# A change to a kernel

A Trainium2 kernel in raw Bass. Each change is traced through the code before it is run; then its result is given, and at the end why.

## The inputs

From the reference program:

~~~python
D_MODEL = 1024
BATCH = 1
SEQ = 1024
DEPTH = 2
DEC_BATCH = 8
DEC_SEQ = 8
PAST_LEN = 1024
PAGE_SIZE = 128
HEAD_DIM = 64
A_HEADS = 16
A_KV_HEADS = 4
A_GROUP = A_HEADS // A_KV_HEADS
A_WINDOW = 128
A_Q_W = A_HEADS * HEAD_DIM
A_KV_W = A_KV_HEADS * HEAD_DIM
A_QKV_WIDTH = A_Q_W + 2 * A_KV_W
B_SLOTS = 8
B_PATTERNS = ((128, 1), (512, 4), (2048, 16))
B_N_GROUPS = len(B_PATTERNS)
B_HEADS = B_N_GROUPS * B_SLOTS
B_MAX_WINDOW = max(w for w, _ in B_PATTERNS)
D_FF = -(-8 * D_MODEL // (3 * 256)) * 256
N_A_LAYERS = DEPTH // 2
N_B_LAYERS = DEPTH - N_A_LAYERS
BLOCK = 128
EPS = 1e-6
NEG = -1e30
kernel_name = 'yoco_swa_sink_dilated_decode_step'
_drawn_inputs = setup_inputs
def setup_inputs(seed: int = 0) -> dict:
    key = jax.random.key(seed)
    ks = jax.random.split(key, 18)
    wa = min(A_WINDOW, PAST_LEN)
    wb = min(B_MAX_WINDOW, PAST_LEN)
    def nrm(k, shape, scale=1.0):
        return scale * jax.random.normal(k, shape, jnp.float32)
    return {
        'x_prompt': nrm(ks[0], (BATCH, SEQ, D_MODEL)),
        'x_sample': nrm(ks[1], (DEC_BATCH, DEC_SEQ, D_MODEL)),
        'cache_a_k': nrm(ks[2], (N_A_LAYERS, DEC_BATCH, wa, A_KV_HEADS, HEAD_DIM)),
        'cache_a_v': nrm(ks[3], (N_A_LAYERS, DEC_BATCH, wa, A_KV_HEADS, HEAD_DIM)),
        'cache_b_k': nrm(ks[4], (DEC_BATCH, wb, B_SLOTS, HEAD_DIM)),
        'cache_b_v': nrm(ks[5], (DEC_BATCH, wb, B_SLOTS, HEAD_DIM)),
        'g_attn': 1.0 + nrm(ks[6], (DEPTH, D_MODEL), 0.05),
        'g_ffn': 1.0 + nrm(ks[7], (DEPTH, D_MODEL), 0.05),
        'w_qkv_a': nrm(ks[8], (N_A_LAYERS, D_MODEL, A_QKV_WIDTH), D_MODEL ** -0.5),
        'sinks_a': nrm(ks[9], (N_A_LAYERS, A_HEADS), 0.5),
        'w_o_a': nrm(ks[10], (N_A_LAYERS, A_Q_W, D_MODEL), A_Q_W ** -0.5),
        'g_kv': 1.0 + nrm(ks[11], (D_MODEL,), 0.05),
        'w_kv_s': nrm(ks[12], (D_MODEL, 2 * B_SLOTS * HEAD_DIM), D_MODEL ** -0.5),
        'w_q_b': nrm(ks[13], (N_B_LAYERS, D_MODEL, B_HEADS * HEAD_DIM), D_MODEL ** -0.5),
        'w_o_b': nrm(ks[14], (N_B_LAYERS, B_SLOTS * HEAD_DIM, D_MODEL), (B_SLOTS * HEAD_DIM) ** -0.5),
        'w_gate_up': nrm(ks[15], (DEPTH, D_MODEL, 2 * D_FF), D_MODEL ** -0.5),
        'w_down': nrm(ks[16], (DEPTH, D_FF, D_MODEL), D_FF ** -0.5),
        'g_final': 1.0 + nrm(ks[17], (D_MODEL,), 0.05),
    }
def setup_inputs(seed=0):
    import zlib
    import numpy as np
    out = dict(_drawn_inputs(seed))
    spreads = {}
    factors = {}
    for name, (base, spread) in spreads.items():
        noise = np.random.default_rng([zlib.crc32(name.encode()), seed]).standard_normal(out[name].shape)
        drawn = base * np.exp(spread * noise) if base else spread * noise
        out[name] = __import__('jax').numpy.asarray(drawn.astype(out[name].dtype))
    for name, factor in factors.items():
        out[name] = (out[name] * factor).astype(out[name].dtype)
    return out
~~~

## The kernel

This version passes the check below. Parts that the changes do not touch are left out, as marked.

~~~python
import numpy as np
import concourse.bass as bass
from concourse import mybir
from concourse.alu_op_type import AluOpType as ALU
F32 = mybir.dt.float32
F32R = mybir.dt.float32r
ACT = mybir.ActivationFunctionType
P = 128
DM = 1024
SEQ = 1024
NEWB, NEWT = 8, 8
NEW = NEWB * NEWT
TOK = SEQ + NEW
KT = DM // P
HD = 64
A_HEADS, A_KV, A_GRP = 16, 4, 4
B_SLOTS = 8
PATTERNS = ((128, 1), (512, 4), (2048, 16))
NG = len(PATTERNS)
# ... lines 20 to 27 left out
MT = -(-TOK // P)
# ... lines 29 to 46 left out
        self.first, self.groups, self.count, self.depth, self.order = {}, {}, {}, {}, []
# ... lines 48 to 59 left out
        at = self.order.index(name) + 1
# ... lines 61 to 64 left out
def program(nc, t):
    from contextlib import ExitStack
    ctx = ExitStack()
    with ctx:
        base = [16512]
        def at(name, shape, off, dt=F32):
            return nc.alloc_sbuf_tensor_at(name, shape, dt, offset=off)
        def take(nbytes):
            off = base[0]
# ... lines 74 to 78 left out
        XH = at("XH", [P, KT * TOK + 64], o_xh, F32R)
# ... lines 80 to 84 left out
        IDN = at("IDN", [P, P], take(512))
# ... lines 86 to 93 left out
        SM = at("SM", [P, 96], take(384))
        R = base[0]
        assert R + 80000 <= 229344, R
        HH = at("HH", [P, FCH[0] * TOK], R, F32R)
        HL = at("HL", [P, FCH[0] * TOK], R + FCH[0] * W4, F32R)
        GT = at("GT", [P, TOK], R + 52224)
        HT = at("HT", [P, TOK], R + 56576)
        SQ = at("SQ", [P, 2, TOK], R + 60928)
        RB = at("RB", [P, TOK], R + 71680)
        SQS = at("SQS", [P, MT * P], R + 76032)
        YT = at("YT", [P, KT, TOK], R)
        QA = at("QA", [P, 8 * SEQ], R)
        KA = at("KA", [P, 2 * TOK], R + 32768)
        VA = at("VA", [P, MT, 256], R + 41472)
# ... lines 108 to 114 stand in the diff
        KCA = at("KCA", [P, NEWB, 2, P], R)
        VCA = at("VCA", [P, NEWB, 256], R + 8192)
        PSA = at("PSA", [P, NEWB, 192], R + 16384)
        PTA = at("PTA", [P, NEWB, P], R + 22528)
        PTN = at("PTN", [P, NEWB, P], R + 26624)
        TSA = at("TSA", [P, P + 120], R + 30720)
        QB = at("QB", [P, 12 * SEQ], R)
        KB = at("KB", [P, 4 * SEQ], R + 49152)
        QNB = at("QNB", [P, 12, NEW], R + 65536)
        KNB = at("KNB", [P, 4, NEW], R + 68608)
        VNB = at("VNB", [P, 512], R + 69632)
        VST = at("VST", [P, MT, 512], R)
        VG = [at("VG0", [P, 8, 512], o_xh), at("VG1", [P, 8, 512], o_xh + 16384)]
        KP = [at("KP4", [P, 4 * SEQ], o_xl), at("KP16", [P, 4 * SEQ], o_xl + 16384)]
        TAB = [at("TAB1", [P, 8, 256], o_raw), at("TAB4", [P, 8, 256], R), at("TAB16", [P, 8, P], R + 8192)]
        UST = [at("UST0", [P, UROW], o_xh + 32768), at("UST1", [P, UROW], o_xl + 32768)]
        KC = at("KC", [P, 2, 4, KEPT], R + 12288)
        VC = at("VC", [P, 2, 6, 512], R + 36864)
        SQN = at("SQN", [P, NG, 4, 32], o_xl)
        TSB = at("TSB", [P, R16 + R4 + R1], o_xl + 1536)
        TSN = at("TSN", [P, NG, NEW], R + 79872)
        TSW = at("TSW", [P, NG, 120], o_xl + 6144)
# ... lines 137 to 139 left out
        OS = at("OS", [P, P], o_xl + 34400)
        PNB = at("PNB", [P, KEPT + NEW], o_xl + 23968)
        MG = [at("MG0", [P, NG, UROW], o_xl + 27296), at("MG1", [P, NG, UROW], R)]
# ... lines 143 to 149 stand in the diff
            turn mg0 mg1 m_min m_d m_w m_sum m_c m_add m_om m_tr m_hi m_lo rows_out copies""".split()
        S = {n: ctx.enter_context(nc.semaphore("s_" + n)) for n in names}
        xin = [ctx.enter_context(nc.semaphore(f"s_xin{k}")) for k in range(KT)]
        block = ctx.enter_context(nc.Block())
# ... lines 154 to 159 stand in the diff
            if hi - lo == 1:
                body(lo)
            elif hi > lo:
                with eng.Fori(lo, hi, 1) as i:
                    body(i)
        def groups_done(eng, name):
            for j in range(2):
                eng.wait_ge(S[f"free{j}"], PLAN.groups[name] + PLAN.count[name] // 2)
        def keys_of(b):
            w = t["bk_in"]
            w = w[b] if isinstance(b, int) else w[ds(b, 1)].rearrange("b f k -> (b f) k")
            return w.rearrange("(c p) k -> p c k", p=P)[:, :, 0:KEPT]
        def values_of(b):
            w = t["bv_in"]
            w = w[b] if isinstance(b, int) else w[ds(b, 1)].rearrange("b k d -> (b k) d")
# ... lines 175 to 181 left out
        def store_u(sp, body0, dst, g, lo=0, hi=4):
            def body(b):
                for h in range(2):
                    sp.wait_ge(S[f"onorm{h}"], 8 + body0 + b + 1)
                    d = dst[b, h] if isinstance(b, int) else dst[ds(b, 1), h]
                    if g == 2:
                        for r in range(2):
                            dd = d[r] if isinstance(b, int) else d[:, r].rearrange("b i d -> (b i) d")
                            sp.dma_start(dd, UST[h][64 * r:64 * r + 64, :]).then_inc(S[f"ust{h}"], 16)
                    else:
                        dd = d if isinstance(b, int) else d.rearrange("b p d -> (b p) d")
                        sp.dma_start(dd, UST[h][:]).then_inc(S[f"ust{h}"], 16)
            loop(sp, lo, hi, body)
        def store_q(n, j, r):
            q = QB[:, n * SEQ:(n + 1) * SEQ].rearrange("p (r i) -> p r i", r=r)
            for c, w in ((0, 384), (1, 384), (2, 256)):
                src = PS[:, 3 * j + c, 0:w].rearrange("p (i r) -> p r i", r=r)
                rb = RB[:, 384 * c:384 * c + w].rearrange("p (i r) -> p r i", r=r)
                nc.vector.tensor_tensor(q[:, :, 384 * c // r:(384 * c + w) // r], src, rb, ALU.mult)
            nc.vector.tensor_tensor(QNB[:, n, :], PS[:, 3 * j + 2, 256:320], RB[:, SEQ:TOK], ALU.mult).then_inc(S[f"free{j}"], 1)
        def widths_b(g):
            if g == 0:
                return lambda u, first: P if first and u < 4 else 256
            if g == 1:
                return lambda u, first: P if u < 4 else 256
            return lambda u, first: P
        def v_phase(eng, s, which, dst, is_act):
            for m in range(0 if is_act else 1, MT, 2):
# ... lines 210 to 213 left out
                if is_act:
                    nc.scalar.activation(dst(m), PS[:, m % 6, 0:256], ACT.Copy, scale=RST[:, m:m + 1]).then_inc(S["vev_act"], 1)
                else:
                    nc.vector.tensor_scalar(dst(m), PS[:, m % 6, 0:256], RST[:, m:m + 1], None, ALU.mult).then_inc(S["vev_dve"], 1)
# ... lines 218 to 222 left out
        def _(sp):
            def slab(s, j, nk, src):
# ... lines 225 to 227 left out
                sp.dma_start(RAW[:, j, 0:nk * P], src).then_inc(S[f"raw{j}"], 16)
            def slabs(name, w, skip=0):
                s0, n, nk = PLAN.first[name], PLAN.count[name], PLAN.depth[name]
                def pair(i):
                    for j in range(2):
                        src = w[2 * i + j] if isinstance(i, int) else w[ds(2 * i + j, 1)].rearrange("a p n -> (a p) n")
                        slab(s0 + 2 * i + j, j, nk, src)
                loop(sp, skip, n // 2, pair)
# ... lines 236 to 239 left out
            sp.dma_start(IDN[:], t["ident"]).then_inc(S["const"], 16)
            slabs("vA", t["w_vA"])
            sp.wait_ge(S["sqs"], KT)
# ... lines 243 to 249 stand in the diff
            sp.dma_start(TSA[:], t["tabSA"]).then_inc(S["tsa"], 16)
            sp.dma_start(SINKS[:, 0:1], t["sinkS"]).then_inc(S["tsa"], 16)
            slabs("oA", t["w_oA"])
# ... lines 253 to 258 left out
            slabs("qB", t["w_qB"])
            sp.wait_ge(S["wl"], PLAN.end("qB"))
            sp.dma_start(TAB[0][:], t["tabB1"]).then_inc(S["tab1"], 16)
            sp.wait_ge(S["slab"], PLAN.end("qB"))
            sp.wait_ge(S["vst_out"], 32)
            vrow = t["bv"]
            sp.dma_start(VG[0][:], vrow[0:SEQ].rearrange("(n p) d -> p n d", p=P)).then_inc(S["vg0"], 16)
            v4 = vrow[0:SEQ].rearrange("(c p r) d -> r p c d", r=4, p=P)
            for r in range(4):
# ... lines 268 to 274 stand in the diff
            sp.wait_ge(S["pv"], 64 + 32)
            v16 = vrow[0:SEQ].rearrange("(i n r) d -> r i n d", r=2, n=8)
# ... lines 277 to 283 stand in the diff
            sp.dma_start(VC[:, 1], values_of(1)).then_inc(S["vc1"], 16)
            sp.dma_start(TSB[:], t["tabSB"]).then_inc(S["tsb"], 16)
# ... lines 286 to 296 stand in the diff
            def merge_load(b, j):
                src = t["u"][:, ds(b * P, P), :].rearrange("g p d -> p g d")
                sp.dma_start(MG[j][:], src).then_inc(S[f"mg{j}"], 16)
# ... lines 300 to 310 left out
            loop(sp, 1, 4, sample_loads)
# ... lines 312 to 330 left out
        def _(pool):
# ... lines 332 to 335 left out
            def scale(name, gain, lo=0, hi=None):
# ... lines 337 to 342 left out
                        g = GAIN[:, gain * KT:(gain + 1) * KT].unsqueeze(2).to_broadcast([P, KT, P])
                        nc.gpsimd.tensor_tensor(w, w, g, ALU.mult).then_inc(S["scaled"], 1)
                loop(pool, lo, n // 2 if hi is None else hi, pair)
# ... lines 346 to 364 stand in the diff
            pool.wait_ge(S["vev_act"], 5)
            pool.wait_ge(S["vev_dve"], 4)
# ... lines 367 to 377 stand in the diff
            scale("vB", 2)
            scale("qB", 3, 0, 1)
            groups_done(pool, "kB")
            pool.dma_start(t["bkT"], KB[:]).then_inc(S["rows_out"], 16)
            pool.dma_start(t["bkN"], KNB[:]).then_inc(S["rows_out"], 16)
            pool.wait_ge(S["vev_act"], 15)
            pool.wait_ge(S["vev_dve"], 12)
# ... lines 385 to 416 stand in the diff
                if not first:
                    pool.wait_ge(S["sb_s"], b)
                if merged is not None:
                    pool.wait_ge(S["m_om"], merged)
                for kk in range(2):
                    src = QNB[64 * kk:64 * kk + 64, :, ds(b * NEWT, NEWT)]
                    dst = SQN[64 * kk:64 * kk + 64, :, :, 8 * kk:8 * kk + 8].rearrange("p g a n -> p (g a) n")
                    nc.gpsimd.tensor_copy(dst, src).then_inc(S["sb_stage"], 1)
            def merge(b, j, staged):
                pool.wait_ge(S["sb_stage"], 2 * staged)
                pool.wait_ge(S["m_c"], b + 1)
                c = SM[:, 64:88].unsqueeze(2).to_broadcast([P, 24, HD])
                for g in range(NG):
# ... lines 430 to 458 left out
        def _(act):
            def split_hi(name, x, j):
# ... lines 461 to 467 left out
                nc.scalar.copy(WH[:, j, 0:nk * P], RAW[:, j, 0:nk * P]).then_inc(S["wh"], 1)
# ... lines 469 to 483 left out
            def squares(norm, k, j):
# ... lines 485 to 487 left out
                nc.scalar.activation(SQ[:, j, :], XT[:, ds(k * TOK, TOK)], ACT.Square).then_inc(S["sq"], 1)
            def high(k):
                nc.scalar.copy(XH[:, ds(k * TOK, TOK)], XT[:, ds(k * TOK, TOK)]).then_inc(S["xh"], 1)
# ... lines 491 to 517 left out
            def attention(units0, n_bodies, peel, widths, finish):
                def exp_unit(i, u, w):
                    U = units0 + 8 * i + u
                    act.wait_ge(S["ttr"], U + 1)
                    for kk in range(2):
                        h = 2 * u + kk
                        ins = nc.scalar.activation(SB[:, u % 4, kk, 0:w], SB[:, u % 4, kk, 0:w], ACT.Exp,
                                                   bias=SM[:, h:h + 1], scale=-1.0, accum_out=SM[:, 16 + h:17 + h])
                    ins.then_inc(S["exp"], 1)
                def evac(i, u, w):
                    U = units0 + 8 * i + u
                    act.wait_ge(S["tr"], U + 1)
                    if not (isinstance(U, int) and U < 2):
                        act.wait_ge(S["pv"], U - 1)
                    nc.scalar.copy(PT[:, 1, 0:2 * w], PS[:, 3, 0:2 * w]).then_inc(S["pev1"], 1)
                def body(i, prev, cur=True, first=False, prev_first=False):
                    for st in range(8):
                        if cur:
                            exp_unit(i, st, widths(st, first))
                        v = (st - LAG) % 8
                        if v % 2 == 1 and (st >= LAG and cur):
                            evac(i, v, widths(v, first))
                        if v % 2 == 1 and st < LAG and prev is not None:
                            evac(prev, v, widths(v, prev_first))
                        if finish:
                            finish(i, prev, st, cur)
                body(0, None, first=True)
                if peel:
                    body(1, 0, prev_first=True)
                loop(act, 1 + peel, n_bodies, lambda i: body(i, i - 1))
                body(n_bodies, n_bodies - 1, cur=False)
            def finish_a(i, prev, st, cur):
                def es(b, h):
                    act.wait_ge(S["dsink"], 2 * b + h + 1)
                    nc.scalar.activation(SM[:, 48 + 8 * h:56 + 8 * h], SM[:, 32 + 8 * h:40 + 8 * h], ACT.Exp).then_inc(S["esink"], 1)
# ... lines 553 to 559 stand in the diff
                    es(prev, 1)
                if st == 2 and prev is not None:
                    hi(prev, 0)
                if st == 6 and prev is not None:
                    hi(prev, 1)
            act.wait_ge(S["slab"], PLAN.end("qA"))
            attention(0, 8, 1, lambda u, first: P if first else 256, finish_a)
# ... lines 567 to 572 left out
            for q in range(2):
                act.wait_ge(S["sa_tr"], q + 1)
                nc.scalar.copy(PTA[:, 4 * q:4 * q + 4, :], PS[:, 2 + q, :].rearrange("p (b n) -> p b n", b=4)).then_inc(S["sa_evA"], 1)
            for a in range(2):
                act.wait_ge(S["sa_pv"], a + 1)
                for kk in range(2):
                    src = PS[64 * kk:64 * kk + 64, 6 + a, :].rearrange("p (b k g i) -> p k g b i", b=8, k=2, g=4)[:, kk]
                    dst = XH[64 * kk:64 * kk + 64, 0:KT * TOK].rearrange("p (k n) -> p k n", k=KT)[:, 4 * a:4 * a + 4, SEQ:TOK]
                    nc.scalar.copy(dst.rearrange("p g (b i) -> p g b i", b=8), src).then_inc(S["sa_out"], 1)
# ... lines 582 to 591 left out
            act.wait_ge(S["pv"], 64)
# ... lines 593 to 597 left out
            def ffn(l):
                for c, nf in enumerate(FCH):
                    h0, fill0 = PLAN_H[l][c], PLAN.groups[f"gu{l}{c}"]
                    def evac_gu(i, j, s, h0=h0, fill0=fill0):
# ... lines 602 to 604 left out
                        else:
                            act.wait_ge(S["free1"], fill0 + i + 1)
                            nc.scalar.copy(HH[:, ds(i * TOK, TOK)], HT[:]).then_inc(S["hh"], 1)
# ... lines 608 to 627 left out
            act.wait_ge(S["slab"], PLAN.end("qB"))
# ... lines 629 to 637 left out
            def sample_keys(b):
# ... lines 639 to 641 left out
                nc.scalar.copy(PTS[:, 0:4, :], PS[:, 5, :].rearrange("p (c n) -> p c n", c=4)).then_inc(S["sb_evA"], 1)
            def sample_out(b):
# ... lines 644 to 646 left out
                nc.scalar.copy(OS[:], PS[:, 7, 0:P]).then_inc(S["sb_os"], 1)
                act.wait_ge(S["sb_otr"], b + 1)
                for kk in range(2):
                    src = PS[64 * kk:64 * kk + 64, 2, 0:P].rearrange("p (a n) -> p a n", a=4)[:, :, 8 * kk:8 * kk + 8]
                    dst = XH[64 * kk:64 * kk + 64, 0:4 * TOK].rearrange("p (k n) -> p k n", k=4)[:, :, ds(SEQ + b * NEWT, NEWT)]
                    nc.scalar.copy(dst, src).then_inc(S["sb_oh"], 1)
            def merge_out(b):
                act.wait_ge(S["m_tr"], b + 1)
                dst = XH[:, 0:4 * TOK].rearrange("p (k n) -> p k n", k=4)[:, :, ds(b * P, P)]
                nc.scalar.copy(dst, PS[:, 0, :].rearrange("p (k n) -> p k n", k=4)).then_inc(S["m_hi"], 1)
# ... lines 657 to 687 left out
        def _(dve):
# ... lines 689 to 710 left out
            def low(x, k, j=None):
                dve.wait_ge(S["xh"], KT * x + k + 1)
                nc.vector.tensor_tensor(XL[:, ds(k * TOK, TOK)], XT[:, ds(k * TOK, TOK)],
                                        XH[:, ds(k * TOK, TOK)].bitcast(F32), ALU.subtract).then_inc(S["xn"], 1)
# ... lines 715 to 742 left out
            def evac_kA(i, j, s):
                dve.wait_ge(S["slab"], s + 1)
                times_rms(KA[:, j * TOK:j * TOK + 768], j, 0, 768)
                times_rms(KA[:, j * TOK + 768:(j + 1) * TOK], j, 768, 320).then_inc(S[f"free{j}"], 1)
# ... lines 747 to 750 left out
            def evac_rows(dst, new):
                def evac(i, j, s):
                    dve.wait_ge(S["slab"], s + 1)
                    n = 2 * i + j
                    times_rms(dst[:, ds(n * SEQ, 768)], j, 0, 768)
                    times_rms(dst[:, ds(n * SEQ + 768, 256)], j, 768, 256)
                    times_rms(new[:, ds(n, 1), :].rearrange("p a n -> p (a n)"), j, SEQ, NEW).then_inc(S[f"free{j}"], 1)
                return evac
            t_phase("qA", evac_rows(QA, QNA), prefetch=False)
            def attention(units0, n_bodies, peel, widths, table, loaded, init, stats, stats_read, norm, extra):
                first_of_all = lambda i: i == 0 and units0 in (0, 64)
                def scores(i, u, w):
                    U = units0 + 8 * i + u
                    dve.wait_ge(S["score"], U + 1)
                    if not (isinstance(U, int) and U < 4):
                        dve.wait_ge(S["tr"], U - 3)
                    if u % 4 == 0 and not (isinstance(i, int) and first_of_all(i)):
                        dve.wait_ge(*stats_read(i, u // 4))
                    dve.wait_ge(S[loaded], 16)
                    dve.sem_inc(S["turn"], 1)
# ... lines 771 to 777 stand in the diff
                    U = units0 + 8 * i + u
                    dve.wait_ge(S["tr"], U + 1)
                    if not (isinstance(U, int) and U < 2):
                        dve.wait_ge(S["pv"], U - 1)
                    nc.vector.tensor_copy(PT[:, 0, 0:2 * w], PS[:, 2, 0:2 * w]).then_inc(S["pev0"], 1)
                def body(i, prev, cur=True, first=False, prev_first=False):
                    for st in range(8):
                        if cur:
                            scores(i, st, widths(st, first))
                        v = (st - LAG) % 8
                        if v % 2 == 0 and st >= LAG and cur:
                            evac(i, v, widths(v, first))
                        if v % 2 == 0 and st < LAG and prev is not None:
                            evac(prev, v, widths(v, prev_first))
                        if st == LAG + 4 and cur:
                            stats(i, 0)
                        if st == LAG and prev is not None:
                            stats(prev, 1)
                        if st == PV_LAG + 3 - 8 and prev is not None:
                            norm(prev, 0)
                        if st == PV_LAG + 7 - 8 and prev is not None:
                            norm(prev, 1)
                        if extra:
                            extra(i, prev, st, cur)
# ... lines 802 to 806 left out
            def stats_a(b, h):
                dve.wait_ge(S["esink"], 2 * b + h + 1)
                lo = 8 * h
                nc.vector.tensor_tensor(SM[:, 64 + lo:72 + lo], SM[:, 16 + lo:24 + lo], SM[:, 48 + lo:56 + lo], ALU.add).then_inc(S["rl"], 1)
                dve.wait_ge(S["rl"], 4 * b + 2 * h + 1)
                nc.vector.reciprocal(SM[:, 80 + lo:88 + lo], SM[:, 64 + lo:72 + lo]).then_inc(S["rl"], 1)
            def norm_a(b, h):
                lo = 8 * h
                dve.wait_ge(S["rl"], 4 * b + 2 * h + 2)
                dve.wait_ge(S["pv"], 8 * b + 4 * h + 4)
                if not (isinstance(b, int) and b == 0):
                    dve.wait_ge(S["otr"], 2 * b + h - 1)
                nc.vector.tensor_tensor(OSB[:, h, :].rearrange("p (a d) -> p a d", a=8),
                                        PS[:, 4 + h, :].rearrange("p (a d) -> p a d", a=8),
                                        SM[:, 80 + lo:88 + lo].unsqueeze(2).to_broadcast([P, 8, HD]),
                                        ALU.mult).then_inc(S[f"onorm{h}"], 1)
            def extra_a(i, prev, st, cur):
                def dsink(b, h):
                    lo = 8 * h
                    dve.wait_ge(S["ttr"], 8 * b + 4 * h + 4)
                    nc.vector.tensor_tensor(SM[:, 32 + lo:40 + lo], SM[:, lo:lo + 8], NSINK[:, lo:lo + 8],
                                            ALU.subtract).then_inc(S["dsink"], 1)
                def lo_part(b, h):
# ... lines 830 to 836 stand in the diff
                if st == 7 and cur:
                    dsink(i, 1)
                if st == 3 and prev is not None:
# ... lines 840 to 845 left out
            dve.wait_ge(S["slab"], PLAN.end("qA"))
            attention(0, 8, 1, lambda u, first: P if first else 256,
                      lambda u, kk, w: TABA[:, 2 * u + kk, 256 - w:256], "tabA", lambda h: NSINK[:, h:h + 1], stats_a,
                      lambda i, h: (S["rl"], 4 * i - 2 + 2 * h), norm_a, extra_a)
# ... lines 850 to 856 stand in the diff
            for b in range(NEWB):
                dve.wait_ge(S["sa_s"], b + 1)
                nc.vector.tensor_tensor_reduce(out=PSA[:, b, 0:P], in0=PS[:, b % 2, 0:P], in1=TSA[:, 0:P], scale=-SCALE,
# ... lines 860 to 876 left out
            for a in range(2):
                for kk in range(2):
                    dve.wait_ge(S["sa_out"], 2 * a + kk + 1)
                    src = PS[64 * kk:64 * kk + 64, 6 + a, :].rearrange("p (b k g i) -> p k g b i", b=8, k=2, g=4)[:, kk]
                    xh, xl = (X[64 * kk:64 * kk + 64, 0:KT * TOK].rearrange("p (k n) -> p k n", k=KT)[:, 4 * a:4 * a + 4, SEQ:TOK]
                              .rearrange("p g (b i) -> p g b i", b=8) for X in (XH, XL))
                    nc.vector.tensor_tensor(xl, src, xh.bitcast(F32), ALU.subtract).then_inc(S["sa_outlo"], 1)
# ... lines 884 to 909 left out
            dve.wait_ge(S["pv"], 64)
# ... lines 911 to 960 left out
            def stats_b(g):
                def stats(b, h):
                    n = 4 * g + b
                    dve.wait_ge(S["exp"], 64 + 8 * n + 4 * h + 4)
# ... lines 965 to 967 left out
                    nc.vector.tensor_copy(UST[h][:, 520:528], SM[:, 16 + 8 * h:24 + 8 * h]).then_inc(S["stat"], 1)
                return stats
            def norm_b(g):
                def norm(b, h):
                    dve.wait_ge(S["pv"], 64 + 32 * g + 8 * b + 4 * h + 4)
                    nc.vector.tensor_copy(UST[h][:, 0:512], PS[:, 4 + h, :]).then_inc(S[f"onorm{h}"], 1)
                return norm
            dve.wait_ge(S["slab"], PLAN.end("qB"))
# ... lines 976 to 983 left out
            def sample(b, j):
                nc.vector.tensor_copy(TSN[:], TSW[:, :, ds(56 - 8 * b, NEW)]).then_inc(S["sb_tab"], 1)
# ... lines 986 to 1001 left out
            def weights(b, j):
# ... lines 1003 to 1023 left out
                nc.vector.tensor_tensor(SM[:, 64:88].rearrange("p (g h) -> p g h", g=NG),
                                        SM[:, 40:64].rearrange("p (g h) -> p g h", g=NG),
                                        SM[:, 16:24].unsqueeze(1).to_broadcast([P, NG, 8]), ALU.mult).then_inc(S["m_c"], 1)
            def sums(b, j):
# ... lines 1028 to 1039 left out
                rl = SM[:, 9:10]
                nc.vector.tensor_scalar(PNB[:, 0:256], q[:, 0:256], rl, None, ALU.mult)
                nc.vector.tensor_scalar(PNB[:, 256:768], q[:, 512:1024], rl, None, ALU.mult)
                nc.vector.tensor_scalar(PNB[:, 768:832], q[:, 1152:1216], rl, None, ALU.mult).then_inc(S["sb_p"], 1)
# ... lines 1044 to 1049 left out
            def sample_out(b):
                for kk in range(2):
                    dve.wait_ge(S["sb_oh"], 2 * b + kk + 1)
                    src = PS[64 * kk:64 * kk + 64, 2, 0:P].rearrange("p (a n) -> p a n", a=4)[:, :, 8 * kk:8 * kk + 8]
                    hi, lo = (XH[64 * kk:64 * kk + 64, z * TOK:(z + 4) * TOK].rearrange("p (k n) -> p k n", k=4)[:, :, ds(SEQ + b * NEWT, NEWT)]
                              for z in (0, 4))
                    nc.vector.tensor_tensor(lo, src, hi.bitcast(F32), ALU.subtract).then_inc(S["sb_ol"], 1)
# ... lines 1057 to 1091 left out
        def _(pe):
            mm = nc.tensor.matmul
# ... lines 1094 to 1117 left out
            def sums(norm, columns=False):
                pe.wait_ge(S["sqs"], KT * (norm + 1))
                for c, (a, w) in enumerate(CH):
                    if c == 2:
                        pe.wait_ge(S["std"], PLAN_S[norm] + 1)
                    mm(PS[:, 6 + c % 2, 0:w], ONES[:], SQS[:, a:a + w], start=True, stop=True).then_inc(S["sums"], 1)
# ... lines 1124 to 1128 left out
            def v_phase(s, which, after):
                groups_done(pe, after)
                pe.wait_ge(S["wl"], s + 2)
                for m in range(MT):
# ... lines 1133 to 1137 left out
                    for k in range(KT):
                        for n, (w, x) in enumerate(((WH, XH), (WH, XL), (WL, XH))):
                            ins = mm(PS[:, m % 6, 0:256].rearrange("p (a n) -> p a n", a=2),
# ... lines 1141 to 1152 left out
            pe.wait_ge(S["ones"], 1)
            pe.wait_ge(S["pad"], 1)
            t_phase("kA", XHT, XLT, xn_ready(0), 0, True)
# ... lines 1156 to 1169 stand in the diff
                    U = units0 + 8 * i + u
                    pe.wait_ge(S["exp"], U + 1)
                    if not (isinstance(U, int) and U < 2):
                        pe.wait_ge(S[f"pev{u % 2}"], units0 // 2 + 4 * i + u // 2)
                    for kk in range(2):
                        for c in range(w // P):
                            ins = nc.tensor.transpose(PS[:, 2 + u % 2, kk * w + c * P:kk * w + (c + 1) * P],
                                                      SB[:, u % 4, kk, c * P:(c + 1) * P], IDN[:])
                    ins.then_inc(S["tr"], 1)
                def pv(i, u, w, first):
# ... lines 1180 to 1185 stand in the diff
                            ins = mm(PS[:, 4 + u // 4, o:o + HD], PT[:, u % 2, kk * w + c * P:kk * w + (c + 1) * P],
                                     values(i, u, kk, c, w, first), start=(c == 0), stop=(c == w // P - 1))
                    ins.then_inc(S["pv"], 1)
                def body(i, prev, cur=True, first=False, prev_first=False):
                    for st in range(8):
                        if cur:
                            scores(i, st, widths(st, first), first)
                        for lag, what in ((LAG, transposes), (PV_LAG, pv)):
                            v = (st - lag) % 8
                            own = st >= lag
                            if own and not cur or not own and prev is None:
                                continue
                            b, f = (i, first) if own else (prev, prev_first)
                            if what is pv:
                                if loaded and first and v == 0:
                                    loaded()
                                pv(b, v, widths(v, f), f)
                            else:
                                transposes(b, v, widths(v, f))
# ... lines 1205 to 1236 stand in the diff
                if b >= 2:
                    pe.wait_ge(S["sa_ttr"], 2 * b - 2)
                for a in range(2):
                    for kk in range(2):
                        r, o = slice(64 * kk, 64 * kk + 64), 32 * (2 * a + kk)
                        q = QNS[r, a, b, :]
                        mm(PS[o:o + 32, b % 2, 0:P], q, KCA[r, b, a, :], start=True, stop=True)
                        ins = mm(PS[o:o + 32, b % 2, P:192], q, KA[r, a * TOK + SEQ:(a + 1) * TOK], start=True, stop=True)
                ins.then_inc(S["sa_s"], 1)
            pe.wait_ge(S["sa_p"], 3)
            for q in range(2):
                for b in range(4):
                    ins = nc.tensor.transpose(PS[:, 2 + q, b * P:(b + 1) * P], PSA[:, 4 * q + b, 0:P], IDN[:])
# ... lines 1250 to 1256 left out
            pe.wait_ge(S["olo"], 16)
            for a in range(2):
                for b in range(NEWB):
                    o = PS[:, 6 + a, b * 64:(b + 1) * 64]
                    mm(o, VCA[:, b, a * P:(a + 1) * P], PTA[:, b, a * 64:(a + 1) * 64], start=True, stop=False)
                    ins = mm(o, VA[0:NEW, 8, a * P:(a + 1) * P], PTN[0:NEW, b, a * 64:(a + 1) * 64], start=False, stop=True)
# ... lines 1263 to 1272 left out
            t_phase("kB", XHT, XLT, xn_ready(2), 2, True)
            for q in range(2):
                v_phase(PLAN.first["vB"] + 2 * q, 1 + q, "kB")
# ... lines 1276 to 1284 stand in the diff
                    elif g == 1:
# ... lines 1286 to 1292 stand in the diff
                    p, h = u % 4, u // 4
                    if g == 0:
                        m = 0 if first and h == 0 else 2 * i - 1 + h + c
                    elif g == 1:
                        m = 2 * i + c
# ... lines 1298 to 1309 stand in the diff
                pe.wait_ge(S[f"kc{j}"], 16 * raw_count(b, j))
                if not (isinstance(b, int) and b == 0):
                    pe.wait_ge(S["sb_ttr"], 4 * b)
                for p in range(4):
                    o = slice(32 * p, 32 * p + 32)
                    mm(PS[o, 3, 0:512], SQN[:, 2, p, :], KC[:, j, p, 0:512], start=True, stop=True)
                    mm(PS[o, 4, 0:512], SQN[:, 1, p, :], KC[:, j, p, 256:768], start=True, stop=True)
                    k1 = KC[:, j, p, 256:768].rearrange("p (c n) -> p c n", c=2)[:, :, 192:256]
                    mm(PS[o, 1, 0:P].rearrange("p (c n) -> p c n", c=2), SQN[:, 0, p, :], k1, start=True, stop=True)
                    for g in range(NG):
                        c0 = P + g * NEW
                        ins = mm(PS[o, 1, c0:c0 + NEW], SQN[:, g, p, :], KNB[:, p, :], start=True, stop=True)
# ... lines 1322 to 1329 left out
            def sample_values(b, j, first=False):
# ... lines 1331 to 1339 left out
                nc.tensor.transpose(PS[0:NEW, 6, 256:384], PNB[:, KEPT:KEPT + NEW], IDN[:]).then_inc(S["sb_tr"], 1)
# ... lines 1341 to 1359 left out
                nc.tensor.transpose(PS[:, 2, 0:P], OS[:], IDN[:]).then_inc(S["sb_otr"], 1)
            pe.wait_ge(S["onorm0"], 8 + 12)
            pe.wait_ge(S["onorm1"], 8 + 12)
# ... lines 1363 to 1419 left out
    for g, keys in ((2, ko[0:512]), (1, ko[256:768]), (0, np.concatenate([ko[448:512], ko[704:768]]))):
# ... lines 1421 to 1495 left out
~~~

## The check

Each version is built for the chip and then run in the instruction-level simulator with its race detector on. The run must end, and the outputs must be finite and agree with the reference within bounds. A version can fail by a data race, a semaphore race, a deadlock, NaN or inf, wrong values, a read of memory that it has not written, or a refusal by the build. The simulator fills memory that was never written with NaN and refuses most reads of bytes that still belong to an earlier tile. The race detector takes semaphore waits and drains, with what follows from them, as order. Queue order serves between TensorE's matmuls and transposes, except in the row-tile case below; on another engine it does not order a compute instruction's write after an earlier compute instruction's read, whatever the distance. It also counts as data races, when nothing orders them, two engines on one PSUM bank and 32-partition quadrant, reads included; two matmuls from different row tiles of one tiling mode into one bank and quadrant; and two Pool instructions in which different Q7 cores both read or both write the same 16 partitions, the cores being counted from each operand's start partition. A wait on an engine's compute instruction covers its earlier compute instructions. Most reads of SBUF or PSUM bytes last written under another tensor's name are refused, padding included.

## Change 1, to the kernel above

~~~diff
--- before.py
+++ after.py
@@ -108,7 +108,6 @@
         TABA = at("TABA", [P, 16, 256], R + 50688)
         QNA = at("QNA", [P, 8, NEW], R + 67072)
         QNS = at("QNS", [P, 2, NEWB, 32], R + 69120)
-        STG = at("STG", [P, 16, P], R + 71680)
         SB = at("SB", [P, 4, 2, 256], o_wh)
         PT = at("PT", [P, 2, 512], o_wl)
         OSB = at("OSB", [P, 2, 512], o_wl + 4096)
@@ -143,7 +142,7 @@
         PS = ctx.enter_context(nc.psum_tensor("PS", [P, 8, 512], F32))
         names = """raw0 raw1 wh wl slab free0 free1 vps vev_act vev_dve const ones gain pad
             sq sqs sums std rb eps xh xn silu gt yg yp yt yout scaled hh hx
-            stage clear score ttr exp tr pev0 pev1 pv dsink esink rl stat onorm0 onorm1 otr ohi olo
+            score ttr exp tr pev0 pev1 pv dsink esink rl stat onorm0 onorm1 otr ohi olo
             tabA nsink tab1 tab4 tab16 kperm vnew vst_out vg0 vg1 ust0 ust1
             cA tsa sa_q sa_s sa_ttr sa_exp sa_es sa_p sa_tr sa_evA sa_evD sa_pv sa_out sa_outlo
             kc0 kc1 vc0 vc1 tsb sb_tab sb_stage sb_zero sb_s sb_ttr sb_exp sb_p sb_tr sb_evA sb_evD sb_pv sb_os sb_otr sb_oh sb_ol
@@ -154,6 +153,8 @@
         ds = bass.ds
         def bank_parts(j):
             return ((PS[:, 3 * j:3 * j + 2, 0:384], 0, 768), (PS[:, 3 * j + 2:3 * j + 3, 0:CH[2][1]], 768, CH[2][1]))
+        def score_bank(u, kk):
+            return (0, 1, 6, 7)[2 * (u % 2) + kk]
         def like(ap, j_cols):
             return ap.rearrange("p (c n) -> p c n", c=2 if j_cols == 768 else 1)
         def loop(eng, lo, hi, body):
@@ -243,7 +244,7 @@
             sp.dma_start(TABA[:], t["tabA"]).then_inc(S["tabA"], 16)
             sp.dma_start(SINK[:], t["sinks"]).then_inc(S["tabA"], 16)
             slabs("qA", t["w_qA"])
-            sp.wait_ge(S["stage"], 64)
+            sp.wait_ge(S["score"], 64)
             for a in range(2):
                 sp.dma_start(KCA[:, :, a, :], t["ak_in"].rearrange("b (a p) k -> a p b k", a=2)[a]).then_inc(S["cA"], 16)
             sp.dma_start(VCA[:], t["av_in"].rearrange("b k d -> k b d")).then_inc(S["cA"], 16)
@@ -268,7 +269,7 @@
                 sp.dma_start(VG[1][:, 2 * r:2 * r + 2, :], v4[r]).then_inc(S["vg1"], 16)
             u0 = t["u"][0].rearrange("(b h p) d -> b h p d", h=2, p=P)
             store_u(sp, 0, u0, 0, 0, 3)
-            sp.wait_ge(S["stage"], 64 + 32)
+            sp.wait_ge(S["score"], 64 + 32)
             sp.dma_start(TAB[1][:], t["tabB4"]).then_inc(S["tab4"], 16)
             sp.dma_start(TAB[2][:], t["tabB16"]).then_inc(S["tab16"], 16)
             store_u(sp, 0, u0, 0, 3, 4)
@@ -277,7 +278,6 @@
             for r in range(2):
                 sp.dma_start(VG[0][64 * r:64 * r + 64, :, :], v16[r]).then_inc(S["vg0"], 16)
             store_u(sp, 4, t["u"][1].rearrange("(h p b) d -> b h p d", h=2, b=4), 1)
-            sp.wait_ge(S["stage"], 64 + 64)
             sp.wait_ge(S["score"], 64 + 64)
             sp.wait_ge(S["rows_out"], 80)
             sp.dma_start(KC[:, 0], keys_of(0)).then_inc(S["kc0"], 16)
@@ -286,11 +286,10 @@
             sp.dma_start(TSW[:], t["tabSW"]).then_inc(S["tsb"], 16)
             u2 = t["u"][2].rearrange("(i b h r) d -> b h r i d", r=2, h=2, b=4)
             store_u(sp, 8, u2, 2, 0, 3)
-            sp.wait_ge(S["stage"], 64 + 96)
+            sp.wait_ge(S["score"], 64 + 96)
             sp.dma_start(KC[:, 1], keys_of(1)).then_inc(S["kc1"], 16)
             sp.dma_start(VC[:, 0], values_of(0)).then_inc(S["vc0"], 16)
             store_u(sp, 8, u2, 2, 3, 4)
-            sp.wait_ge(S["score"], 64 + 96)
             sp.wait_ge(S["ttr"], 64 + 96)
             sp.wait_ge(S["ust0"], 16 * 16)
             sp.wait_ge(S["ust1"], 16 * 16)
@@ -346,19 +345,6 @@
             scale("kA", 0)
             scale("vA", 0)
             scale("qA", 0, 0, 1)
-            def stage(src, u):
-                for kk in range(2):
-                    r = slice(64 * kk, 64 * kk + 64)
-                    ins = nc.gpsimd.tensor_copy(STG[r, 2 * u + kk, :], src[r])
-                ins.then_inc(S["stage"], 1)
-            def clear_stage(n):
-                nc.gpsimd.memset(STG[:], 0.0).then_inc(S["clear"], 1)
-                pool.wait_ge(S["clear"], n)
-            def stage_a(i, first=False):
-                for u in range(8):
-                    if not first:
-                        pool.wait_ge(S["score"], 8 * i + u - 7)
-                    stage(QA[:, ds(u * SEQ + i * P, P)], u)
             groups_done(pool, "kA")
             ka = KA[:].rearrange("p (a n) -> p a n", a=2)
             pool.dma_start(t["akT"], ka[:, :, SEQ - P:TOK]).then_inc(S["rows_out"], 16)
@@ -367,11 +353,6 @@
             pool.dma_start(t["avN"][0:P], VA[:, 7, :]).then_inc(S["rows_out"], 16)
             pool.dma_start(t["avN"][P:P + NEW], VA[0:NEW, 8, :]).then_inc(S["rows_out"], 16)
             scale("qA", 0, 1)
-            groups_done(pool, "qA")
-            clear_stage(1)
-            stage_a(0, True)
-            loop(pool, 1, 8, stage_a)
-            pool.wait_ge(S["stage"], 64)
             for c in range(len(FCH)):
                 scale(f"gu0{c}", 1)
             scale("kB", 2)
@@ -385,32 +366,15 @@
             pool.dma_start(t["bv"][0:SEQ].rearrange("(n p) d -> p n d", p=P), VST[:, 0:8, :]).then_inc(S["vst_out"], 16)
             pool.dma_start(t["bv"][SEQ:TOK], VST[0:NEW, 8, :]).then_inc(S["vst_out"], 16)
             scale("qB", 3, 1)
-            groups_done(pool, "qB")
-            clear_stage(2)
-            def stage_b(g, i):
-                for u in range(8):
-                    pool.wait_ge(S["score"], 64 + 32 * g + 8 * i + u - 7)
-                    stage(QB[:, ds((4 * g + u % 4) * SEQ + (2 * i + u // 4) * P, P)], u)
             def reorder(p, x):
                 r = PATTERNS[1 + x][1]
-                nc.gpsimd.tensor_copy(KP[x][:, ds(p * SEQ, SEQ)].rearrange("p (r i) -> p r i", r=r),
-                                      KB[:, ds(p * SEQ, SEQ)].rearrange("p (i r) -> p r i", r=r)).then_inc(S["kperm"], 1)
-            def stage_keys(i, first=False):
-                for u in range(8):
-                    if not first:
-                        pool.wait_ge(S["score"], 64 + 8 * i + u - 7)
-                    stage(QB[:, ds((u % 4) * SEQ + (2 * i + u // 4) * P, P)], u)
-                    if u % 4 == 3:
-                        x = u // 4
-                        pool.wait_ge(S["stage"], 64 + 8 * i + u + 1)
-                        reorder(i, x)
-                        pool.wait_ge(S["kperm"], 2 * i + x + 1)
+                nc.gpsimd.tensor_copy(KP[x][:, p * SEQ:(p + 1) * SEQ].rearrange("p (r i) -> p r i", r=r),
+                                      KB[:, p * SEQ:(p + 1) * SEQ].rearrange("p (i r) -> p r i", r=r)).then_inc(S["kperm"], 1)
             pool.wait_ge(S["slab"], PLAN.end("qB"))
-            stage_keys(0, True)
-            loop(pool, 1, 4, stage_keys)
-            for g in range(1, NG):
-                loop(pool, 0, 4, lambda i: stage_b(g, i))
-            pool.wait_ge(S["stage"], 64 + 96)
+            for x in range(2):
+                for p in range(4):
+                    reorder(p, x)
+            pool.wait_ge(S["score"], 64 + 88)
             nc.gpsimd.memset(SQN[:], 0.0).then_inc(S["sb_zero"], 1)
             pool.wait_ge(S["sb_zero"], 1)
             def sample(b, first, merged=None):
@@ -553,7 +517,7 @@
                 def hi(b, h):
                     act.wait_ge(S["otr"], 2 * b + h + 1)
                     dst = XH[:, 0:KT * TOK].rearrange("p (k n) -> p k n", k=KT)[:, 4 * h:4 * h + 4, ds(b * P, P)]
-                    nc.scalar.copy(dst, PS[:, 6 + h, :].rearrange("p (k n) -> p k n", k=4)).then_inc(S["ohi"], 1)
+                    nc.scalar.copy(dst, PS[:, 4 + h, :].rearrange("p (k n) -> p k n", k=4)).then_inc(S["ohi"], 1)
                 if st == 4 and cur:
                     es(i, 0)
                 if st == 0 and prev is not None:
@@ -771,7 +735,7 @@
                     for kk in range(2):
                         h = 2 * u + kk
                         ins = nc.vector.tensor_tensor_reduce(
-                            out=SB[:, u % 4, kk, 0:w], in0=PS[:, u % 2, kk * w:(kk + 1) * w], in1=table(u, kk, w),
+                            out=SB[:, u % 4, kk, 0:w], in0=PS[:, score_bank(u, kk), 0:w], in1=table(u, kk, w),
                             scale=-SCALE, scalar=init(h), op0=ALU.add, op1=ALU.min, accum_out=SM[:, h:h + 1])
                     ins.then_inc(S["ttr"], 1)
                 def evac(i, u, w):
@@ -830,7 +794,7 @@
                     dve.wait_ge(S["ohi"], 2 * b + h + 1)
                     xl = XL[:, 0:KT * TOK].rearrange("p (k n) -> p k n", k=KT)[:, 4 * h:4 * h + 4, ds(b * P, P)]
                     xh = XH[:, 0:KT * TOK].rearrange("p (k n) -> p k n", k=KT)[:, 4 * h:4 * h + 4, ds(b * P, P)]
-                    nc.vector.tensor_tensor(xl, PS[:, 6 + h, :].rearrange("p (k n) -> p k n", k=4),
+                    nc.vector.tensor_tensor(xl, PS[:, 4 + h, :].rearrange("p (k n) -> p k n", k=4),
                                             xh.bitcast(F32), ALU.subtract).then_inc(S["olo"], 1)
                 if st == 3 and cur:
                     dsink(i, 0)
@@ -850,7 +814,6 @@
             dve.wait_ge(S["tsa"], 32)
             nc.vector.tensor_scalar(SINKS[:, 1:2], SINKS[:, 0:1], -1.0, None, ALU.mult).then_inc(S["nsink"], 1)
             dve.wait_ge(S["nsink"], 2)
-            dve.wait_ge(S["stage"], 64)
             for a in range(2):
                 nc.vector.tensor_copy(QNS[:, a].rearrange("p b (g i) -> p b g i", g=4),
                                       QNA[:, 4 * a:4 * a + 4, :].rearrange("p g (b i) -> p b g i", b=NEWB)).then_inc(S["sa_q"], 1)
@@ -1156,14 +1119,13 @@
             v_phase(PLAN.first["vA"], 0, "kA")
             v_read(1)
             t_phase("qA", XHT, XLT, None)
-            def attention(units0, n_bodies, peel, widths, keys, values, finish, loaded=None):
+            def attention(units0, n_bodies, widths, queries, keys, values, finish, loaded=None):
                 def scores(i, u, w, first):
                     U = units0 + 8 * i + u
-                    pe.wait_ge(S["stage"], U + 1)
                     if not (isinstance(U, int) and U < 2):
                         pe.wait_ge(S["ttr"], U - 1)
                     for kk in range(2):
-                        ins = mm(PS[:, u % 2, kk * w:(kk + 1) * w], STG[:, 2 * u + kk, :], keys(i, u, w, first),
+                        ins = mm(PS[:, score_bank(u, kk), 0:w], queries(kk, i, u), keys(kk, i, u, w, first),
                                  start=True, stop=True)
                     ins.then_inc(S["score"], 1)
                 def transposes(i, u, w):
@@ -1180,6 +1142,8 @@
                     pe.wait_ge(S[f"pev{u % 2}"], units0 // 2 + 4 * i + u // 2 + 1)
                     if u % 4 == 0 and not (isinstance(i, int) and units0 + i == 0):
                         pe.wait_ge(S[f"onorm{u // 4}"], units0 // 8 + i)
+                        if units0 == 0:
+                            pe.wait_ge(S["olo"], 2 * i + u // 4 - 1)
                     for kk in range(2):
                         o = (2 * (u % 4) + kk) * HD
                         for c in range(w // P):
@@ -1205,32 +1169,31 @@
                         if finish:
                             finish(i, prev, st, cur)
                 body(0, None, first=True)
-                if peel:
-                    body(1, 0, prev_first=True)
-                loop(pe, 1 + peel, n_bodies, lambda i: body(i, i - 1))
+                for i in range(1, n_bodies):
+                    body(i, i - 1, prev_first=i == 1)
                 body(n_bodies, n_bodies - 1, cur=False)
             def finish_a(i, prev, st, cur):
                 def otr(b, h):
                     pe.wait_ge(S[f"onorm{h}"], b + 1)
-                    if not (isinstance(b, int) and b == 0):
-                        pe.wait_ge(S["olo"], 2 * b + h - 1)
                     for c in range(4):
-                        ins = nc.tensor.transpose(PS[:, 6 + h, c * P:(c + 1) * P], OSB[:, h, c * P:(c + 1) * P], IDN[:])
+                        ins = nc.tensor.transpose(PS[:, 4 + h, c * P:(c + 1) * P], OSB[:, h, c * P:(c + 1) * P], IDN[:])
                     ins.then_inc(S["otr"], 1)
                 if st == 1 and prev is not None:
                     otr(prev, 0)
                 if st == 5 and prev is not None:
                     otr(prev, 1)
-            def keys_a(i, u, w, first):
-                a = u // 4
-                return KA[:, ds(a * TOK + (0 if first else (i - 1) * P), w)]
+            def half(kk):
+                return slice(64 * kk, 64 * kk + 64)
+            def queries_a(kk, i, u):
+                return QA[half(kk), u * SEQ + i * P:u * SEQ + (i + 1) * P]
+            def keys_a(kk, i, u, w, first):
+                k0 = u // 4 * TOK + (0 if first else (i - 1) * P)
+                return KA[half(kk), k0:k0 + w]
             def values_a(i, u, kk, c, w, first):
-                a = u // 4
-                m = 0 if first else i - 1 + c
-                d = (2 * a + kk) * HD
-                return VA[:, ds(m, 1), d:d + HD].rearrange("p m d -> p (m d)")
+                d = (2 * (u // 4) + kk) * HD
+                return VA[:, 0 if first else i - 1 + c, d:d + HD]
             groups_done(pe, "qA")
-            attention(0, 8, 1, lambda u, first: P if first else 256, keys_a, values_a, finish_a)
+            attention(0, 8, lambda u, first: P if first else 256, queries_a, keys_a, values_a, finish_a)
             pe.wait_ge(S["cA"], 48)
             pe.wait_ge(S["sa_q"], 2)
             for b in range(NEWB):
@@ -1276,9 +1239,14 @@
             v_read(3)
             t_phase("qB", XHT, XLT, None)
             groups_done(pe, "qB")
+            def queries_b(g):
+                def queries(kk, i, u):
+                    q0 = (4 * g + u % 4) * SEQ + (2 * i + u // 4) * P
+                    return QB[half(kk), q0:q0 + P]
+                return queries
             def keys_b(g):
                 src = KB if g == 0 else KP[g - 1]
-                def keys(i, u, w, first):
+                def keys(kk, i, u, w, first):
                     p, h = u % 4, u // 4
                     if g == 0:
                         off = 0 if first and h == 0 else (2 * i - 1 + h) * P
@@ -1286,7 +1254,7 @@
                         off = 2 * i * P
                     else:
                         off = (2 * i + h) * P
-                    return src[:, ds(p * SEQ + off, w)]
+                    return src[half(kk), p * SEQ + off:p * SEQ + off + w]
                 return keys
             def values_b(g):
                 def values(i, u, kk, c, w, first):
@@ -1298,12 +1266,12 @@
                     else:
                         m = 2 * i + h
                     d = (2 * p + kk) * HD
-                    return VG[g % 2][:, ds(m, 1), d:d + HD].rearrange("p m d -> p (m d)")
+                    return VG[g % 2][:, m, d:d + HD]
                 return values
             for g in range(NG):
                 if g:
-                    pe.wait_ge(S["kperm"], 8)
-                attention(64 + 32 * g, 4, int(g == 0), widths_b(g), keys_b(g), values_b(g), None,
+                    pe.wait_ge(S["kperm"], 4 * g)
+                attention(64 + 32 * g, 4, widths_b(g), queries_b(g), keys_b(g), values_b(g), None,
                           lambda: pe.wait_ge(S[f"vg{g % 2}"], (16, 64, 48)[g]))
             def sample_scores(b, j):
                 pe.wait_ge(S["sb_stage"], 2 * b + 2)
~~~

### Trace

1. Hunks in order.
   - STG (R+71680, 8192 bytes) goes.
   - Semaphores `stage` and `clear` go.
   - `score_bank(u, kk)` gives banks 0,1 for even u and 6,7 for odd u.
   - sp: `stage` waits become `score` waits at 64, 96 and 160. The `stage` wait beside score 128 goes.
   - Pool: staging goes. `reorder` runs eight times, x outer and p inner. The SQN memset waits for score 152.
   - ACT `hi` and DVE `lo_part` read bank 4+h instead of 6+h.
   - DVE reads scores from `score_bank`, and its `stage` 64 wait before QNS goes.
   - PE: the `stage` wait goes, operands become 64-row halves of QA/KA/QB/KB/KP, bodies are unrolled, `otr` writes bank 4+h, and `pv` waits for `olo`.
   - PE: the kperm wait changes from 8 to `4 * g`.

2. Are the new score matmuls legal and exact? `queries_a` gives [64, 128] and `keys_a` gives [64, w], both starting at partition 64*kk, with fp32 output of at most 256 columns in one bank. The former STG block held zeros in the other half, so K=64 gives the same product. The row tile follows the operands' start partition, as the Trainium skill states under TensorE packing. Both operands start at 0 or both at 64.

3. Do two row tiles share a bank? Unit 0: kk=0 to bank 0, kk=1 to bank 1. Unit 1: 6 and 7. Unit 2 returns to 0 and 1 after `ttr >= 1`. Unit 63 uses 6 and 7 after `ttr >= 62`. Among these score matmuls each bank always gets the same kk, so no two of their row tiles meet. `score` sits on the kk=1 matmul, and a wait on it covers the kk=0 one.

4. First use of banks 6 and 7 is unit 1 of A, with no ttr wait. Their earlier user is `sums`, whose results feed RB. `evac_rows` uses RB, and `groups_done(pe, "qA")` waits for those evacuations. Some readers of `sums` are in left-out lines. For B, unit 64 waits for ttr 63 and follows `groups_done(pe, "qB")`. Nothing printed leaves a reader open.

5. Banks 4 and 5 now hold both pv output and otr output. otr(b, h) waits for `onorm{h} >= b+1`, after the norm read. hi waits for otr, lo for ohi. pv(i, 0) waits for olo 2i-1, which is exactly lo(i-1, 0): i=1 gives 1, i=7 gives 13. pv(i, 4) waits for 2i, which is lo(i-1, 1): i=1 gives 2, i=7 gives 14. pv(0, 0) and pv(0, 4) skip the wait, and no otr precedes them. Each reuse is ordered.

6. Can those olo waits deadlock? PV_LAG is left out, but norm(prev, 0) at st PV_LAG-5 and otr(prev, 0) at st 1 require 5 or 6. pv(i, 0) is then at st 5 or 6. It needs otr at st 1, hi at st 2 and lo, whose trigger at st 3 is printed. pv(i, 4) is at st 1 or 2 of the next body. It needs otr at st 5 and hi at st 6 of body i; the matching lo trigger is partly left out. DVE's scores(i, 7) needs only PE's st 7, which is already past. No cycle appears.

7. Unrolled bodies: `prev_first=i == 1` is now also true for g=1 and g=2, where peel was 0. `widths_b(1)` and `widths_b(2)` ignore `first`, and values use it only for g=0. `loaded` fires only with v == 0, which is in the own body. The widths agree with DVE and ACT.

8. QA overwrite. sp writes KCA and VCA at R to R+16384 after score 64, once PE has read all of QA. PSA at R+16384 is written by DVE after `sa_s`, later in PE order. QNS ends at R+71168 and overlaps neither QA nor KA. The removed DVE wait guarded Pool reads that no longer exist.

9. QB overwrite. TAB4 and TAB16 cover R to R+12288, rows 0 to 2 of group 0; score 96 covers them. KC[:,0] covers R+12288 to R+24576 with KEPT = 768 (the PNB slices give that): rows 3 to 5, groups 0 and 1; score 128 covers them. KC[:,1] and VC[:,0] cover rows 6 to 11; score 160 covers them.

10. VC[:, 1] remains. VC starts at R+36864, and one j slice is 6*512*4 = 12288 bytes, so VC[:,1] is R+49152 to R+61440. KB is R+49152 to R+65536. The write thus covers KB rows p=0, 1, 2. Who reads KB? PE in group 0 (done by score 96), the bkT DMA (rows_out), and Pool's `reorder(p, x)` for both x.

11. Is `reorder(p, 1)` finished before sp issues `sp.dma_start(VC[:, 1], values_of(1))`? sp's preceding waits are `score >= 64 + 64`, `rows_out >= 80`, and onorm in store_u. Previously PE waited for `kperm >= 8` before group 1, so score 128 implied all eight reorders. Now PE waits for kperm 4 at g=1, covering only x=0, p=0..3. The wait for 8 comes at g=2, after the matmul that brings score to 128.

12. Could another wait carry kperm 5 to 8? rows_out 80 is five DMAs of 16: akT, avN twice, bkT, bkN. Pool issues all of them before the first reorder. vst_out is also earlier. `onorm >= 8 + 4 + 4` needs only group 1's pv, which needs KP[0] and VG[1]. The SQN memset comes after the reorders, but its `sb_zero` is not among sp's printed waits here. Lines 275 to 284 of sp are all printed, and none waits on Pool's later work. DVE lines 976 to 983 are left out; the printed attention code has no kperm wait.

13. So Pool's reads of KB rows 0 to 2 in `reorder(0..2, 1)` have no order against the DMA write of VC[:,1]. In time the reorders probably finish early in group 0, but that is no synchronisation. For this pair the check counts only waits and drains, with what follows from them.

14. The other Pool places. kperm 4 means all of KP[0] for g=1, and 8 means KP[1] for g=2: correct. SQN at o_xl, 1536 bytes, overwrites KP4 after score 152, past group 1's last read at 128. TSB and TSW also lie inside KP4 and come after 128. KP writes overwrite XL after `slab` end qB, so PE has read XL. All reorders start at partition 0, so each Q7 core keeps its own partitions.

15. Values should stay right and no hang shows. The fault met first is the unordered pair on KB's bytes: Pool's x=1 reorder reads against the values DMA into VC[:,1], caused by lowering the kperm wait to 4 before group 1. A data race is forecast. The remaining doubt is an unseen wait in left-out lines.

Verdict before the run: it fails with a data race (chance of passing: 10 in 100).

### Result

The version failed with a data race.

~~~text
RaceCondition: Single-core race (core 0)
WRITE(VC_104) without proper synchronization with prior op READ(KB_89) which is Pool instruction #96, but this WRITE is only synchronized with Pool instructions through #95. The current op is SDMA packets on HWDGE queue of SP (qSPDynamicHW) engines 0,1,2,3,4,5,6,7,8,9,10,11,12,13,14,15 (#170 on engine 0).
Prior Instruction I-1176 :  PL TensorCopy out=[dt.float32@KP16_97_set:[[4096, 128], [1, 1024]]] in=[dt.float32@KB_89_set:[[4096, 128], [1, 16], [16, 64]]]  update:S[s_kperm]++1
Current Instruction I-599 :  SP DMACopy out=[dt.float32@VC_104_set+3072:[[6144, 128], [512, 6], [1, 512]]] in=[dt.float32@in_bv_in_set+524288:[[512, 128], [65536, 6], [1, 512]]] queue=qSPDynamicHW mode=Copy oob_is_err=True cce_op=AluOpType.bypass single_packet=False ant_dge_precooked=True  update:S[s_vc1]+=16
~~~

## Trying a fix

Step 13 found this. Pool instruction #96 is `reorder(0, 1)`, reading KB row 0 into KP16. The SP DMA is `VC[:, 1]`, `values_of(1)`. Order through #95 is `kperm` 4, PE's `4 * g` wait. SP must itself wait for `kperm` 8, keeping the split.

~~~diff
--- before.py
+++ after.py
@@ -282,4 +282,5 @@
             sp.wait_ge(S["rows_out"], 80)
             sp.dma_start(KC[:, 0], keys_of(0)).then_inc(S["kc0"], 16)
+            sp.wait_ge(S["kperm"], 8)
             sp.dma_start(VC[:, 1], values_of(1)).then_inc(S["vc1"], 16)
             sp.dma_start(TSB[:], t["tabSB"]).then_inc(S["tsb"], 16)
~~~

Eight reorders raise `kperm` to exactly 8, so the wait covers every Pool read of KB before the `VC[:, 1]` write. Pool waits only for `slab` before them, which SP has already passed, so no deadlock is added. The remaining risk is a second fault hidden by the first: banks 6 and 7 against left-out readers of `sums`, or the reuse of banks 4 and 5 through left-out lines. Chance of passing: 85 in 100.

The patched version passed the check.

The run confirms that `sp.wait_ge(S["kperm"], 8)` closes the race with no deadlock, in the simulator; the patched version was not run on a chip. It cures the fault and keeps the split wait. On SP, only `VC[:, 1]` and the later work may be held for the x=1 copies; no other printed place needs mending. "Pool waits only for `slab`" is too narrow: waits such as `groups_done(pool, "kB")` also precede the reorders.

## Why change 1 failed

The deciding rule is the check's own: only waits and drains, with what follows from them, order a DMA write after another engine's read. Before the change PE waited for `kperm` 8 ahead of group 1, so SP's wait for `score` 128 carried all eight reorders. SP's deleted wait for `stage` 128 carried them as well, since Pool issued that copy after the last reorder; the lower `kperm` threshold left the x=1 reorders uncovered because the staging was gone too.

On a chip the hazard is real: the Trainium skill's overview calls unsynchronized access to the same memory by independent engines a real hazard. A late Pool would put V-cache rows into KP[1] and so into group 2's scores. Whether timing ever allows that was not run.

The trace in hindsight. The forecast was right. Step 11 decided it, with step 10's addresses and step 12's search for another wait. The recounts of steps 10 to 12 hold. Step 12 rests partly on DVE lines 976 to 983, step 4 on left-out readers of `sums`, and step 6 on left-out LAG values and on the left-out `lo_part` calls, of which only the condition `if st == 3 and prev is not None:` is printed. Step 13's "probably finish early" is a timing guess. The result settles step 12's doubt: no unseen wait covered the x=1 reorder. The patched version passed, so the doubts in steps 4 and 6 close for the simulator too.

To carry over. When a change removes a wait, or lowers its threshold to what the immediate consumer needs, check which later overwrites of the producer's buffers relied on the old wait, directly or through another engine's semaphore.
